# A change to a kernel

A Trainium2 kernel in Tile. Each change is traced through the code before it is run; then its result is given, and at the end why.

## The inputs

From the reference program:

~~~python
D_MODEL = 1024
BATCH = 1
SEQ = 1024
DEPTH = 1
N_HEADS = 8
HEAD_DIM = 64
ATT_WIDTH = N_HEADS * HEAD_DIM
PATTERNS = ((128, 1), (512, 4), (2048, 16))
SSM_GROUPS = 16
SSM_GROUP_CH = 16
SSM_WIDTH = SSM_GROUPS * SSM_GROUP_CH
SSM_STATE = 64
D_FF = 2048
CONV_W = 3
IN_WIDTH = 3 * ATT_WIDTH + SSM_WIDTH + 2 * D_MODEL
EPS = 1e-6
NEG_INF = -1e30
CHUNK = 128
A_GROUPS = 8
A_WIDTH = 512
A_HEAD = A_WIDTH // A_GROUPS
B_WIDTH = 512
CONV_WIDTH = 3
C_WIDTH = 512
POOL_WINDOWS = (2, 4, 8, 16)
C_GROUP = C_WIDTH // len(POOL_WINDOWS)
IN_TOTAL = 3 * A_WIDTH + 4 * B_WIDTH + 2 * C_WIDTH + 3 * D_MODEL
RMS_EPS = 1e-6
LN_EPS = 1e-5
_first_inputs = second_inputs
_narrow_inputs = second_inputs
_drawn_inputs = setup_inputs
def setup_inputs(seed=0):
    out = dict(first_inputs(seed))
    for name, value in second_inputs(seed + 1).items():
        if name != "x":
            out[name + "_2"] = value
    return out
def setup_inputs(seed=0):
    import zlib
    import numpy as np
    out = dict(_drawn_inputs(seed))
    spreads = {}
    factors = {'g_mix': 8.0,
     'b_gate': 8.0,
     'a_re': 64.0,
     'a_im': 46.8,
     'log_dt': 55.544,
     'b_re': 64.0,
     'b_im': 57.88,
     'c_re': 64.0,
     'c_im': 58.752,
     'b_glu': 8.0,
     'g_ffn': 5.034,
     'b_conv': 7.328}
    for name, (base, spread) in spreads.items():
        noise = np.random.default_rng([zlib.crc32(name.encode()), seed]).standard_normal(out[name].shape)
        drawn = base * np.exp(spread * noise) if base else spread * noise
        out[name] = __import__('jax').numpy.asarray(drawn.astype(out[name].dtype))
    for name, factor in factors.items():
        out[name] = (out[name] * factor).astype(out[name].dtype)
    return out
~~~

## The kernel

This version passes the check below. Parts that the changes do not touch are left out, as marked.

~~~python
import math
import heapq
from contextlib import ExitStack
import numpy as np
import concourse.bass as bass
import concourse.tile as tile
from concourse import mybir
from concourse._compat import with_exitstack
F32 = mybir.dt.float32
F32R = mybir.dt.float32r
I32 = mybir.dt.int32
AF = mybir.ActivationFunctionType
ALU = mybir.AluOpType
D = 1024
S = 1024
NT = 8
EPS = 1e-6
LN_EPS = 1e-5
GC0 = 0.044715
GC1 = 0.7978845608028654
MAGIC = 12582912.0
NSLOT = 50
STRIDE = 1 << 24
TICK = 3413.33
PE0 = 900
HOLD = {"": {"vector": 60, "scalar": 300}, "lastdown": {"vector": 220, "scalar": 30}, "A_v": {"vector": 0, "scalar": 220}, "v": {"vector": 60, "scalar": 300}, "gates": {"vector": 220, "scalar": 0}, "us": {"vector": 220, "scalar": 0}, "qk": {"vector": 220, "scalar": 0}, "attn": {"vector": 60, "scalar": 300}}
LEAD = 300
NLATE = 3
FILLS = (10, 1, 3, 1, 3, 3, 3, 3, 3, 2, 3, 4, 4, 4, 4, 4, 0, 5, 1, 3, 3, 4, 4, 4, 4, 4, 4, 4, 4, 0, 2, 4, 2, 2, 2, 2)
STAGES = (('b', 3), ('c', 4), ('a', 0), ('n', 2))
XL = "avva"
D5 = (3, 6)
X2T = 2
SB = "data"
NSTEP = 3
SA2 = 2
NADA = 4
ADS = "vvvvvvvv"
COLR = 1
ADA_LATE = 8
ADA_AT = tuple(range(30, 30))
NORM = "aavvvaav"
XS = "vpdaaeda"
NWARM = 14
NPRE = 6
NPF = 4
KEEP = 4
ATF = (0, 2, 0, 0, 0, 0, 2, 2, 2, 2)
ATP = (0, 2, 0, 0, 0, 0, 2, 2, 2, 2)
LEADO = 100
FA = 2
LEADD = 150
FLEAD = 120
FAR = ("w_down",)
UPS = list(range(16))
NRR = 6
LEADR = 120
LOPS = 5
NW2 = 9
NO = 6
WPOOL = set([0, 1, 2, 3])
_VEC = {}
_NV = 0
# ... lines 64 to 70 left out
_SSMV = {}
_NS = 0
# ... lines 73 to 78 left out
_RAW = set()
def _items():
    it = []
# ... lines 82 to 87 left out
    for n in range(8 - NLATE):
        it.append(("B", "w_in", n, 1792, 128))
    for n in (0, 4, 1, 5, 2, 6, 3, 7):
        it.append(("B", "w_in", n, 0, 128))
    for n in range(8 - NLATE, 8):
        it.append(("B", "w_in", n, 1792, 128))
    for n in range(8):
        it.append(("Y1", None, n, 0, 0))
    for h in range(2):
        for k in range(4):
            it.append(("A", "w_out", k, 512 * h, 512))
    def raw(w, n, c):
        _RAW.add(len(it))
        it.append(("B", w, n, c, 128))
    for n in UPS[:NPF]:
        raw("w_up", n, 0)
    for n in UPS:
        raw("w_up", n, 0)
        raw("w_up", n, 2048)
    for th in range(2):
        for a in range(8):
            for h in range(2):
                it.append(("A", "w_down", a, 512 * h, 512))
    o = {}
    p = 0
# ... lines 113 to 116 left out
    ps = []
# ... lines 118 to 125 left out
    ps += [(n, "u", n, "za") for n in range(4)]
    for n, a, m, b in ps[:NPRE]:
        raw("w_in_2", n, o[a])
    for i, (n, a, m, b) in enumerate(ps):
        if i == 14:
            it.append(("WP", None, 0, 0, 0))
        raw("w_in_2", n, o[a])
        raw("w_in_2", m, o[b])
    it.append(("WS", None, 0, 0, 0))
    for w in ("w_pb_2", "w_pc_2", "w_pa_2"):
        for n in range(0, 8, 2):
            it.append(("P", w, n, 0, 0))
    for h in range(2):
        for k in range(4):
            it.append(("A", "w_o_2", k, 512 * h, 512))
    return it
_ITEMS = _items()
def _item_cols(i):
    return {"A": 1024, "B": 1024, "U": 1024, "P": 1024, "Y1": 768, "WS": 1024, "WP": 512}[i[0]]
class Plan:
    def __init__(self, nc):
        self.nc = nc
        self.ops = []
        self.hist = {}
        self.tag = {}
        self.cap = {}
        self.group = {}
        self.glim = {}
        self.label = ""
        self.sub = ""
        self.after = ()
        for e in ("tensor", "vector", "scalar", "gpsimd", "sync"):
            setattr(self, e, _Engine(self, e))
    def buffers(self, pool, n):
        self.pool, self.cap["s"] = pool, n
        self.base = pool.tile([128, 1024], F32, tag="s0", name="base")
        self.dt, self.made = {}, {}
    def buffer(self, dt, group=None):
        name = f"s{len(self.dt)}"
        t = bass.AP(self.base.tensor, len(self.dt) * STRIDE, self.base.ap)
        self.tag[name], self.dt[name] = "s", dt
        if group:
            self.group[name] = group
        return t if dt == F32 else t.bitcast(dt)
    def name(self, ap):
        n = ap.tensor.name
        return f"s{ap.offset // STRIDE}" if n == self.base.tensor.name else n
    def placed(self, ap):
        if not isinstance(ap, bass.AP) or ap.tensor.name != self.base.tensor.name:
            return ap
        n = self.name(ap)
        if n not in self.made:
            self.made[n] = self.pool.tile([128, 1024], self.dt[n], tag=f"s{self.place[n]}", name=n)
        t = bass.AP(self.made[n].tensor, ap.offset % STRIDE, ap.ap)
        return t if ap.dtype == t.dtype else t.bitcast(ap.dtype)
    def own(self, t, tag, cap, group=None):
        self.tag[t.tensor.name] = tag
        self.cap[tag] = cap
        if group:
            self.group[t.tensor.name] = group
        return t
    def region(self, ap):
        name, off, dims = self.name(ap), ap.offset % STRIDE, ap.ap
        if name in self.tag and dims[0][0]:
            pitch = dims[0][0]
            p0, c0 = divmod(off, pitch)
            c1 = c0 + 1 + sum(s * (n - 1) for s, n in dims[1:])
            if self.tag[name] in ("mm", "tr"):
                return name, 0, 128, 0, 1024
            return name, p0, p0 + dims[0][1], c0, c1
        return name, 0, 1, off, off + 1 + sum(s * (n - 1) for s, n in dims)
# ... lines 197 to 228 left out
    def columns(self, rhs):
        n = math.prod(rhs.shape[1:])
        return n if rhs.dtype == F32R else 4 * n
# ... lines 232 to 258 left out
    def shared(self, method, kw):
        a = [kw.get("in0"), kw.get("in1")]
        return method in ("tensor_tensor", "scalar_tensor_tensor") and all(
            x is not None and self.tag.get(self.name(x), "s") not in ("mm", "tr") for x in a)
# ... lines 263 to 285 left out
        early = {g: np.zeros(n, np.int32) for g in self.cap}
# ... lines 287 to 411 left out
        return sorted(range(n), key=lambda i: (start[i], i))
    def issue(self):
        for i in self.schedule():
            eng, method, args, kw = self.ops[i][:4]
            args, kw = [self.placed(a) for a in args], {k: self.placed(a) for k, a in kw.items()}
            hook(getattr(getattr(self.nc, eng), method)(*args, **kw), self.ops[i][7] + f"|{self.start[i]:.0f}|{i}")
class _Engine:
    def __init__(self, plan, eng):
        self._plan, self._eng = plan, eng
    def __getattr__(self, method):
        return lambda *a, **k: self._plan.add(self._eng, method, a, k)
def hook(ins, label):
    pass
@with_exitstack
def kernel_body(ctx: ExitStack, tc: tile.TileContext, x, wts, wada, vecs, rows, ssmv, wglu, ttab, iden,
# ... lines 427 to 429 left out
    slots = ctx.enter_context(tc.tile_pool(name="slots", bufs=1))
    nc.buffers(slots, NSLOT)
    cst = ctx.enter_context(tc.tile_pool(name="cst", bufs=1))
    sm = ctx.enter_context(tc.tile_pool(name="sm", bufs=24))
    mmp = ctx.enter_context(tc.tile_pool(name="mmp", bufs=2, space=bass.MemoryType.PSUM))
    trp = ctx.enter_context(tc.tile_pool(name="trp", bufs=4, space=bass.MemoryType.PSUM))
    dram = ctx.enter_context(tc.tile_pool(name="dram", bufs=1, space=bass.MemoryType.DRAM))
    uid = [0]
    nc.glim = {"r": 5, "w": 14, "rr": NRR, "w2": NW2, "o": NO}
    def nm(p):
        uid[0] += 1
        return f"{p}{uid[0]}"
    def slot(p, dt=F32, group=None):
        return nc.buffer(dt, group)
    def raw(g="r"):
        return slot("r", group=g)
    def small(w=8, dt=F32):
        return nc.own(sm.tile([128, w], dt, tag=f"sm{w}", name=nm("sm")), f"sm{w}", 24)
    def mm_ps():
        return nc.own(mmp.tile([128, 1024], F32, tag="mm", name=nm("mm")), "mm", 2)
    def tr_ps():
        return nc.own(trp.tile([128, 512], F32, tag="tr", name=nm("tr")), "tr", 4)
    def dump(key, ap):
        if key in dbg:
            t = nc.gpsimd.dma_start(out=dbg[key], in_=ap)
    vt = nc.own(cst.tile([128, _NV], F32, name="vt"), "cst", 99)
    idn = nc.own(cst.tile([128, 128], F32, name="idn"), "cst", 99)
    ones = nc.own(cst.tile([128, 128], F32, name="ones"), "cst", 99)
    onesr = nc.own(cst.tile([128, 128], F32R, name="onesr"), "cst", 99)
    hb = nc.own(cst.tile([128, 32], F32, name="hb"), "cst", 99)
    mod = nc.own(cst.tile([128, 32], F32, name="mod"), "cst", 99)
    ra2 = nc.own(cst.tile([128, 8], F32, name="ra2"), "cst", 99)
    half = nc.own(cst.tile([128, 2], F32, name="half"), "cst", 99)
    mod1 = nc.own(cst.tile([128, 16], F32, name="mod1"), "cst", 99)
    def vec(n, i=0, w=1):
        o, _ = _VEC[n]
        return vt[:, o + i:o + i + w]
    def dtile(p, n, dt=F32):
        return [dram.tile([128, 1024], dt, name=f"{p}{i}") for i in range(n)]
    v_d = dram.tile([1024, 1024], F32R, name="v_d")
    ga_d = dtile("ga_d", 8)
    gs_d = dtile("gs_d", 8)
    ssm_d = dtile("ssm_d", 4, F32R)
    gt_d = dtile("gt_d", 2)
    h_d = dtile("h_d", 8)
    x2_d = dtile("x2_d", 8)
    o1_d = dtile("o1_d", max(NPF, NPRE))
    f_d = dtile("f_d", 16)
    bb_d = dtile("bb_d", 4)
    cc_d = dtile("cc_d", 4)
    vq_d = dram.tile([128, 4096], F32, name="vq_d")
    g2_d = [dtile(f"g2{i}_d", 8) for i in range(3)]
    def load(o, i, eng=None, lead=LEAD):
        n = len(nc.ops) - lead
        nc.after = (n,) if n > 0 else ()
        (eng or nc.gpsimd).dma_start(out=o, in_=i)
        nc.after = ()
    def load_in(o, i):
        load(o, i, nc.sync)
    def mm(ps, l, r, start, stop):
        nc.tensor.matmul(out=ps, lhsT=l, rhs=r, start=start, stop=stop)
    def act(o, i, f, scale=1.0, bias=0.0, acc=None):
        kw = {}
        if acc is not None:
            kw["accum_out"] = acc
        nc.scalar.activation(out=o, in_=i, func=f, scale=scale, bias=bias, **kw)
    def acopy(o, i, scale=1.0):
        nc.scalar.activation(out=o, in_=i, func=AF.Copy, scale=scale)
    def tt(o, a, b, op):
        nc.vector.tensor_tensor(out=o, in0=a, in1=b, op=op)
    def ts(o, a, s1, s2, op0, op1=None):
        if op1 is None:
            nc.vector.tensor_scalar(out=o, in0=a, scalar1=s1, scalar2=None, op0=op0)
        else:
            nc.vector.tensor_scalar(out=o, in0=a, scalar1=s1, scalar2=s2, op0=op0, op1=op1)
    def stt(o, a, s, b, op0, op1):
        nc.vector.scalar_tensor_tensor(out=o, in0=a, scalar=s, in1=b, op0=op0, op1=op1)
    def f32(ap):
        return ap.bitcast(F32)
    def split(hi, lo, src, scale=None, eng=None):
        if scale is None:
            nc.scalar.copy(out=hi, in_=src)
            (eng or nc.vector).tensor_tensor(out=lo, in0=src, in1=f32(hi), op=ALU.subtract)
        else:
            acopy(hi, src, scale)
            stt(lo, src, scale, f32(hi), ALU.mult, ALU.subtract)
    def rsq(v, h, w):
        y = small(w)
        t = small(w)
        ts(y.bitcast(I32), v.bitcast(I32), 1, None, ALU.logical_shift_right)
        ts(y.bitcast(I32), y.bitcast(I32), -1, 0x5F3759DF, ALU.mult, ALU.add)
        for _ in range(3):
            tt(t, y, y, ALU.mult)
            tt(t, t, h, ALU.mult)
            stt(y, t, 1.5, y, ALU.add, ALU.mult)
        return y
    class Stream:
        def __init__(self, ra, sa):
            self.i = self.d = self.s = 0
            self.ra, self.sa = ra, sa
            self.raw, self.sp = {}, {}
            self.on_pool = WPOOL | set(range(46, 50))
        def dma_to(self, j):
            while self.d <= min(j, len(_ITEMS) - 1):
                late = self.d in _RAW
                t = raw("rr" if late else "r")
                w = _item_cols(_ITEMS[self.d])
                n = len(nc.ops) - (LEADR if late else LEADD)
                nc.after = (n,) if (late or _ITEMS[self.d][1] in FAR) and n > 0 else ()
                nc.sync.dma_start(out=t[:, :w], in_=wts[self.d][:, :w])
                nc.after = ()
                self.raw[self.d] = t
                self.d += 1
        def split_to(self, j):
            while self.s <= min(j, len(_ITEMS) - 1):
                it = _ITEMS[self.s]
                if self.s in _RAW:
                    self.s += 1
                    continue
                self.dma_to(self.s)
                r = self.raw.pop(self.s)
                w = _item_cols(it)
                if it[0] == "WS":
                    rv = r.rearrange("p (g t) -> p g t", g=8)
                    nc.gpsimd.affine_select(out=rv, in_=rv, pattern=[[0, 8], [1, 128]], compare_op=ALU.is_ge,
                                            fill=0.0, base=0, channel_multiplier=-1)
                hi, lo = slot("wh", F32R, group="w"), slot("wl", F32R, group="w")
                nc.scalar.copy(out=hi[:, :w], in_=r[:, :w])
                e = nc.gpsimd if self.s in self.on_pool else nc.vector
                e.tensor_tensor(out=lo[:, :w], in0=r[:, :w], in1=f32(hi[:, :w]), op=ALU.subtract)
                self.sp[self.s] = (hi, lo)
                self.s += 1
        def take(self):
            self.dma_to(self.i + self.ra)
            r = self.raw.pop(self.i)
            self.i += 1
            self.s = max(self.s, self.i)
            return r
        def get(self):
            self.dma_to(self.i + self.ra)
            self.split_to(self.i + self.sa)
            r = self.sp.pop(self.i)
            self.i += 1
            return r
    st = Stream(0, 0)
    def kview(w, k, n):
        return w.rearrange("p (k n) -> p k n", k=k)
    class Act:
        def __init__(self):
            self.full = {}
            self.half = {}
        def get(self, k, t0, t1):
            if k in self.full:
                h, l = self.full[k]
                return h[:, t0:t1], l[:, t0:t1]
            th = t0 // 512
            t = self.half[k, th]
            a, b = t0 - 512 * th, t1 - 512 * th
            return t[:, 0, a:b], t[:, 1, a:b]
    def mmB(ps, w, a, nk, ths=(0, 1)):
        for k in range(nk):
            wh, wl = w(k)
            f, l = k == 0, k == nk - 1
            xs = {th: a.get(k, 512 * th, 512 * th + 512) for th in ths}
            o = {th: ps[:, 512 * th:512 * th + 512] if len(ths) > 1 else ps for th in ths}
            for th in ths:
                mm(o[th], wh, xs[th][0], f, False)
            for th in ths:
                mm(o[th], wh, xs[th][1], False, False)
            for th in ths:
                mm(o[th], wl, xs[th][0], False, l)
    def wB(item):
        h, l = item
        hv, lv = kview(h, 8, 128), kview(l, 8, 128)
        return lambda k: (hv[:, k, :], lv[:, k, :])
    def mmA(ps, xs, ws):
        n = len(xs)
        for k in range(n):
            (xh, xl), (wh, wl) = xs[k], ws[k]
            mm(ps, xh, wh, k == 0, False)
            mm(ps, xh, wl, False, False)
            mm(ps, xl, wh, False, k == n - 1)
    def wA1(item):
        h, l = item
        hv, lv = kview(h, 2, 512), kview(l, 2, 512)
        return [(hv[:, k, :], lv[:, k, :]) for k in range(2)]
    def wA(items):
        return [p for i in items for p in wA1(i)]
    class Seven:
        def __init__(self, nk):
            self.nk, self.p = nk, {}
        def first(self, k, p):
            h, l = slot("sh", F32R), slot("sl", F32R)
            split(h, l, p)
            self.put(k, ("a11", "a12"), h, l)
        def put(self, k, names, h, l):
            for i, n in enumerate(names):
                self.p[n, k] = h[:, 512 * i:512 * i + 512], l[:, 512 * i:512 * i + 512]
        def rest(self, ps, qs):
            lo = lambda t: t[:, 0:512]
            hi = lambda t: t[:, 512:1024]
            ns = [slot("ns") for _ in ps]
            def put(name, k, src, e):
                t = slot("sb", F32R)
                split(lo(t), hi(t), src, None, e)
                self.p[name, k] = lo(t), hi(t)
            v, g = nc.vector, nc.gpsimd
            ks = range(self.nk)
            for k in ks:
# ... lines 639 to 642 left out
                put("s2", k, hi(n), v)
                g.tensor_tensor(out=lo(q), in0=lo(p), in1=lo(q), op=ALU.subtract)
            for k in ks:
                yield
                put("s3", k, lo(qs[k]), g if k < 2 else v)
            for k in ks:
                yield
                put("s1", k, lo(ns[k]), v)
                g.tensor_tensor(out=hi(ps[k]), in0=hi(ps[k]), in1=hi(ns[k]), op=ALU.subtract)
            for k in ks:
                yield
                put("a22", k, hi(qs[k]), v)
            for k in ks:
                yield
                put("s4", k, hi(ps[k]), g)
    class Weights:
        def __init__(self, nk, order):
            self.h, self.w, self.got = 128 * nk, {}, {}
            self.made = self.used = 0
            self.gen = self.make(order)
        def operand(self, key, src):
            h = self.h
            t = slot("wb", F32R, group="w2")
            split(t[:, 0:h], t[:, 512:512 + h], src)
            self.w[key] = t[:, 0:h], t[:, 512:512 + h]
            self.made += 1
        def make(self, order):
            h = self.h
            def pool(o, a, b, op):
                nc.gpsimd.tensor_tensor(out=o, in0=a, in1=b, op=op)
            raws = {}
            for what, key in order:
                if what == "item":
                    self.got[key] = st.get()
                    continue
                if what in ("pair", "early0", "late"):
                    r1 = raws[key] = st.take()
                else:
                    r1 = raws.pop(key)
                b11, b21 = r1[:, 0:h], r1[:, h:2 * h]
                if what == "early1":
                    self.operand((key, "b21"), b21)
                    yield
                    continue
                if what != "late":
                    self.operand((key, "b11"), b11)
                    yield
                    if what == "early0":
                        continue
                r2 = st.take()
                b12, b22 = r2[:, 0:h], r2[:, h:2 * h]
                pool(b12, b22, b12, ALU.subtract)
                pool(b11, b12, b11, ALU.add)
                self.operand((key, "t2"), b11)
                yield
                if what == "pair":
                    self.operand((key, "b21"), b21)
                    yield
                self.operand((key, "t3"), b12)
                yield
                pool(b12, b22, b11, ALU.subtract)
                self.operand((key, "t1"), b12)
                yield
                pool(b21, b21, b11, ALU.subtract)
                self.operand((key, "t4"), b21)
                yield
                self.operand((key, "b22"), b22)
                raws.pop(key)
                yield
        def pop(self, key):
            self.used += 1
            while self.made < self.used + LOPS and next(self.gen, 0) is None:
                pass
            return self.w.pop(key)
    def product(X, W, key, ps, a, b, on):
        wh, wl = W.pop((key, b))
        kw = {"skip_group_check": True} if on else {}
        for k in range(X.nk):
            xh, xl = X.p[a, k]
            c = slice(128 * k, 128 * k + 128)
            for i, (l_, r_) in enumerate(((wh, xh), (wh, xl), (wl, xh))):
                nc.tensor.matmul(out=ps, lhsT=l_[:, c], rhs=r_, start=not on and not k and not i,
                                 stop=k == X.nk - 1 and i == 2, **kw)
    def halves(X, W, key):
        o1 = slot("o1", group="o")
        pa = tr_ps()
        product(X, W, key, pa, "a11", "b11", False)
        nc.scalar.copy(out=o1[:, 512:1024], in_=pa)
        yield o1
        product(X, W, key, pa, "a12", "b21", True)
        nc.scalar.copy(out=o1[:, 0:512], in_=pa)
    def first_halves(X, W, keys, d, keep):
        r, last = [], None
        out = self_out[0] = []
        def close(i, g):
            next(g, None)
            if i >= keep:
                nc.gpsimd.dma_start(out=d[i], in_=r[i])
                out.append(d[i])
            else:
                out.append(r[i])
        for i, key in enumerate(keys):
# ... lines 745 to 754 left out
    def turn(early_, at, rest):
        for n in at:
            for _ in range(n):
                next(early_, None)
            next(rest, None)
        for _ in rest:
            pass
        for _ in early_:
            pass
        return self_out[0]
    def fetch_half(pre, i):
        if len(pre) > i and pre[i].tensor.name not in nc.tag and pre[i].tensor.name != nc.base.tensor.name:
            o = slot("o1", group="o")
            load(o, pre[i], nc.sync, LEADO)
            pre[i] = o
    def early(n):
        o = []
        for i in range(n):
            o += [("early0", i)] + [("early1", i - 1)] * (i > 0)
        return o + [("early1", n - 1)]
    def seven(X, W, key, o1=None):
# ... lines 776 to 796 left out
    def sumsq(junk, src, acc):
        act(junk, src, AF.Square, acc=acc)
    def rstd_of(ss, w, eps=EPS, scale=1.0 / D):
        v, h = small(w), small(w)
        ts(v, ss, scale, eps, ALU.mult, ALU.add)
        ts(h, ss, -0.5 * scale, -0.5 * eps, ALU.mult, ALU.add)
        return rsq(v, h, w)
    def tr_evac(srcs, k, oh, ol, gm, sh=None, style="v"):
        ps = tr_ps()
# ... lines 806 to 824 left out
    MOD = {"gt1": 2, "sc2": 3, "sh2": 4, "gt2": 5}
    cact = nc.own(cst.tile([128, 8], F32, name="cact"), "cst", 99)
# ... lines 827 to 840 left out
    def ada_col1(sec, o, bias):
        a = ada_acc.pop(sec)
        ps = tr_ps()
        for j in range(8):
            mm(ps[:, j:j + 1], a[:, 128 * j:128 * j + 128], ones[:, 0:1], True, True)
        tt(o, ps[:, 0:8], vec(bias, 0, 8), ALU.add)
    def ada_sum(sec):
        a = ada_acc.pop(sec)
        h, l = slot("ah", F32R), slot("al", F32R)
        split(h, l, a)
        for j in range(2):
            c = slice(512 * j, 512 * j + 512)
            ps = tr_ps()
            mm(ps, onesr, h[:, c], True, False)
            mm(ps, onesr, l[:, c], False, True)
            yield j, c, ps
    def ada_col(sec, o, bias):
        if not COLR:
            return ada_col1(sec, o, bias)
        t = slot("ac").rearrange("p (k n) -> p k n", k=8)
        for j, _, ps in ada_sum(sec):
            tt(t[:, 4 * j:4 * j + 4, :], ps.rearrange("p (k n) -> p k n", k=4),
               idn.rearrange("p (o n) -> p o n", o=1).to_broadcast([128, 4, 128]), ALU.mult)
        nc.vector.tensor_reduce(out=o, in_=t, op=ALU.add, axis=mybir.AxisListType.X)
        tt(o, o, vec(bias, 0, 8), ALU.add)
    def ada_row(sec, i):
        b = slot("br")
        load_in(b, rows[i].partition_broadcast(128))
        for _, c, ps in ada_sum(sec):
            tt(b[:, c], ps, b[:, c], ALU.add)
        nc.gpsimd.dma_start(out=gt_d[i], in_=b)
# ... lines 872 to 877 left out
        def s_(n, i=0, w=8):
            o, _ = _SSMV[n]
            return sv[:, o + i:o + i + w]
        def T():
            return small(8)
        def op2(a, b, op):
            o = T()
            tt(o, a, b, op)
            return o
        def mul(a, b):
            return op2(a, b, ALU.mult)
        def add(a, b):
            return op2(a, b, ALU.add)
        def sub(a, b):
            return op2(a, b, ALU.subtract)
        def lin(a, s1, s2):
            o = T()
            ts(o, a, s1, s2, ALU.mult, ALU.add)
            return o
        def fma(a, s, b):
            o = T()
            stt(o, a, s, b, ALU.mult, ALU.add)
            return o
        def rnd(a, s):
            o = T()
            ts(o, a, s, MAGIC, ALU.mult, ALU.add)
            ts(o, o, MAGIC, None, ALU.subtract)
            return o
        def pow2(n):
            o = T()
            ts(o, n, MAGIC + 127.0, None, ALU.add)
            ts(o.bitcast(I32), o.bitcast(I32), 23, None, ALU.logical_shift_left)
            return o
# ... lines 911 to 976 left out
        def cmul(o, a, b):
            t1 = mul(pre(a), pre(b))
            t2 = mul(pim(a), pim(b))
            tt(pre(o), t1, t2, ALU.subtract)
            t1 = mul(pre(a), pim(b))
            t2 = mul(pim(a), pre(b))
            tt(pim(o), t1, t2, ALU.add)
# ... lines 984 to 1012 left out
        def spread(ap):
            return ap.rearrange("p a (o c) -> p a o c", o=1).to_broadcast([128, 8, 8, 16])
# ... lines 1015 to 1020 left out
        def pdb(h):
            return pdv[:, h].rearrange("p a (s o) -> p a s o", o=1).to_broadcast([128, 8, 8, 16])
# ... lines 1023 to 1034 left out
        def pab(h):
            return pav[:, h].rearrange("p a (s o) -> p a s o", o=1).to_broadcast([128, 8, 8, 16])
# ... lines 1037 to 1075 left out
        for src, dst in ((wer, wtr), (wei, wti)):
# ... lines 1077 to 1118 left out
            def at(v, m, i0):
                return v.rearrange("p a (i m) -> p a i m", m=2 * d)[:, :, i0:i0 + w, m]
# ... lines 1121 to 1195 left out
    def gelu2(o, ps, t, view=lambda a: a):
        w = ps.shape[-1]
        a, b = t[:, 0:w], t[:, 512:512 + w]
        act(a, ps, AF.Square)
        ts(a, a, GC0, 1.0, ALU.mult, ALU.add)
        tt(a, a, ps, ALU.mult)
        act(b, a, AF.Tanh, scale=GC1)
        stt(o, view(b), 1.0, view(ps), ALU.add, ALU.mult)
# ... lines 1204 to 1218 left out
    NV = 6
    AHEAD = 4
    XB = "eaepadee"
    XC = "vpaappda"
    MERGE = "000111010120212012022212"
    MERGE = MERGE + "2" * (8 - MERGE.count("2"))
    AFT = 1
# ... lines 1226 to 1229 left out
    DMA = "m0 x0 x2 w0 m1 x4 m2 w1 m3 x6".split()
    AD = ('vvmmvmma', 'mvvvvvvm')
    XN = ('va', 'av', 'av', 'vv')
    TOK = ((0, 4), (4, 6), (6, 8))
    def x_load(t0, t1):
        for t in range(t0, t1):
            a = slot("x")
            nc.sync.dma_start(out=a, in_=x[128 * t:128 * t + 128, :])
            xt.append(a)
# ... lines 1239 to 1254 left out
    def mod1_load(k):
        m1_raw[k] = [slot("r"), slot("r")]
        for i in range(2):
            nc.sync.dma_start(out=m1_raw[k][i], in_=wada[2 * k + i])
# ... lines 1259 to 1285 left out
        ps = tr_ps()
# ... lines 1287 to 1290 left out
    def x_tr(k, g, style):
        nc.sub = f"tr{k}.{g}"
        if g == 0:
            u.full[k] = (slot("uh", F32R), slot("ul", F32R))
        t0, t1 = TOK[g]
        uh, ul = (t[:, 128 * t0:128 * t1] for t in u.full[k])
        tr_evac(xt[t0:t1], k, uh, ul, gm1[:, k:k + 1], m1[:, k, 1:2], style)
    ada_q = [(s_, k) for s_ in ("gt1", "sc2", "sh2", "gt2") for k in range(8)]
    def ada_more(n):
        for _ in range(n):
# ... lines 1301 to 1343 left out
    st.sp[0] = (h, l)
    st.s = 1
# ... lines 1346 to 1365 left out
        for _ in range(AHEAD if (k, g) == (0, 0) else 1):
# ... lines 1367 to 1390 left out
    st.sa = 2
    xs = []
    for gh in range(2):
        ps = mm_ps()
# ... lines 1395 to 1408 left out
    def ssm_step():
        next(ssm, None)
# ... lines 1411 to 1413 left out
        for th in range(2):
# ... lines 1415 to 1439 left out
    for _ in ssm:
        pass
    nc.label = "qk"
    st.sa = 0
# ... lines 1444 to 1446 left out
        for th in range(2):
# ... lines 1448 to 1472 left out
    def fill_gen():
        for n in (1, 5, 2, 6, 3, 7):
            yield from qk_gen(n)
        for n in range(8 - NLATE, 8):
            yield from gate_gen(ga_d, 0, n)
    for n in (0, 4):
        for _ in qk_gen(n):
# ... lines 1480 to 1483 left out
    def load_v(hp):
        if hp < 4:
            vv[hp] = []
            for q in range(2):
                a = slot("vv", F32R).rearrange("p (t c) -> p t c", t=4)
                load(a, v_d[512 * q:512 * q + 512, 256 * hp:256 * hp + 256].rearrange("(t p) c -> p t c", p=128))
                vv[hp].append(a)
# ... lines 1491 to 1498 left out
    def load_t(h):
        if h < 8:
            ttile[h] = slot("tt")
            load_in(ttile[h], ttab[h])
# ... lines 1503 to 1532 left out
    def st_a2(h, qp):
        for j, (p, den, w) in enumerate(p_t[h, qp]):
            rd = small(1)
            nc.vector.reciprocal(out=rd, in_=den)
            by = NORM[w // 128 - 1]
            if by == "a":
                act(p[:, :w], p[:, :w], AF.Identity, scale=rd)
            elif by == "v":
                ts(p[:, :w], p[:, :w], rd, None, ALU.mult)
            else:
                nc.gpsimd.tensor_tensor(out=p[:, :w], in0=p[:, :w], in1=rd.to_broadcast([128, w]), op=ALU.mult)
    def st_b(h, qp):
        (pa, _, _), (pb, _, _) = p_t.pop((h, qp))
# ... lines 1546 to 1574 left out
        ps = tr_ps()[:, 0:256]
# ... lines 1576 to 1607 left out
        for _ in range(FILLS[i] if i < len(FILLS) else 0):
            next(fill, None)
    for _ in fill:
        pass
    st.sa = 2
# ... lines 1613 to 1618 left out
    for k in range(2):
        hi, lo = slot("sh", F32R), slot("sl", F32R)
        load(hi, ssm_d[2 * k])
        load(lo, ssm_d[2 * k + 1])
        sa.full[k] = (hi, lo)
    gts = {}
    def load_g(n):
        if n < 8:
            gts[n] = (slot("ga"), slot("gs"))
            load(gts[n][0], ga_d[n])
            load(gts[n][1], gs_d[n])
    load_g(0)
    me = Act()
    for n in range(8):
        load_g(n + 1)
        h, l = st.get()
        hv, lv = kview(h[:, :768], 6, 128), kview(l[:, :768], 6, 128)
        pa = mm_ps()
        mmB(pa, lambda k: (hv[:, k, :], lv[:, k, :]), att, 4)
        pb = mm_ps()
        mmB(pb, lambda k: (hv[:, 4 + k, :], lv[:, 4 + k, :]), sa, 2)
        g1, g2 = gts.pop(n)
        stt(g1, g1, 1.0, pa, ALU.add, ALU.mult)
        stt(g2, g2, 1.0, pb, ALU.add, ALU.mult)
        tt(g1, g1, g2, ALU.add)
        hi, lo = slot("mh", F32R), slot("ml", F32R)
        split(hi, lo, g1, 0.5)
        dump(f"m{n}", g1)
        me.full[n] = (hi, lo)
# ... lines 1648 to 1652 left out
    def load_x(src, t, c):
        if t < NT:
            xh[t] = slot("xr")
            (load_in if src is xsrc else load)(xh[t][:, 0:512], src(t)[:, 512 * c:512 * c + 512])
    xsrc = lambda t: x[128 * t:128 * t + 128, :]
    def proj_half(a, c, src, dst, row):
        w = wA([st.get() for _ in range(4)])
        load_x(src, 0, c)
        load_x(src, 1, c)
        for t in range(NT):
            load_x(src, t + 2, c)
            o = dst(t)
            xr = xh.pop(t)
            xs = [a.get(k, 128 * t, 128 * t + 128) for k in range(8)]
            if row is None and c and t == NT - 1:
                for c_ in (slice(0, 256), slice(256, 512)):
                    ps = tr_ps()[:, 0:256]
                    mmA(ps, xs, [(h[:, c_], l[:, c_]) for h, l in w])
                    stt(o[:, c_], xr[:, c_], ra2[:, t:t + 1], ps, ALU.mult, ALU.add)
                yield t
                continue
            ps = tr_ps()
            mmA(ps, xs, w)
            if row is None:
                stt(o, xr[:, 0:512], ra2[:, t:t + 1], ps, ALU.mult, ALU.add)
            else:
                tt(o, ps, row[:, 512 * c:512 * c + 512], ALU.mult)
                tt(o, o, xr[:, 0:512], ALU.add)
            yield t
    ha = [slot("ha") for _ in range(4)]
    sqA = small(8)
    hA = lambda t: ha[t // 2][:, 512 * (t % 2):512 * (t % 2) + 512]
    for t in proj_half(me, 0, xsrc, hA, rowt):
        nc.gpsimd.dma_start(out=h_d[t][:, 0:512], in_=hA(t))
        sumsq(slot("jk")[:, 0:512], hA(t), sqA[:, t:t + 1])
    hb_t = {}
    xn = {}
    X, xq, xq2 = Seven(4), {}, {}
    def hB(t):
        hb_t[t] = slot("hb")
        return hb_t[t][:, 512:1024]
    def half_tr(th, k, gm, sh):
        s_ = slot("xq")
        for j, kk in enumerate((k, k + 4)):
            ps = tr_ps()
            for i in range(4):
                nc.tensor.transpose(out=ps[:, 128 * i:128 * i + 128], in_=xn[4 * th + i][:, 128 * kk:128 * kk + 128],
                                    identity=idn)
            o = s_[:, 512 * j:512 * j + 512]
            if j and sh is None:
                ts(o, ps, gm(kk), None, ALU.mult)
            elif j:
                ts(o, ps, gm(kk), sh(kk), ALU.mult, ALU.add)
            elif sh is None:
                act(o, ps, AF.Identity, scale=gm(kk))
            else:
                act(o, ps, AF.Identity, scale=gm(kk), bias=sh(kk))
        if th == 0:
            xq[k] = s_
            X.first(k, s_)
        else:
            xq2[k] = s_
    def u2_tr(th, k):
        half_tr(th, k, lambda i: gm2[:, i:i + 1], lambda i: sh2[:, i:i + 1])
    sq = None
    for t in proj_half(me, 1, xsrc, hB, rowt):
        if t % 4 == 0:
            sq = small(4)
        b = hb_t[t]
        nc.gpsimd.dma_start(out=h_d[t][:, 512:1024], in_=b[:, 512:1024])
        j = t % 4
        sumsq(slot("jk")[:, 0:512], b[:, 512:1024], sq[:, j:j + 1])
        if j == 3:
            tt(sq, sq, sqA[:, t - 3:t + 1], ALU.add)
            r = rstd_of(sq, 4)
            for jj in range(4):
                tt_ = t - 3 + jj
                xn[tt_] = hb_t.pop(tt_)
                act(xn[tt_][:, 0:512], hA(tt_), AF.Identity, scale=r[:, jj:jj + 1])
                ts(xn[tt_][:, 512:1024], xn[tt_][:, 512:1024], r[:, jj:jj + 1], None, ALU.mult)
        if t in (4, 5, 6, 7):
            u2_tr(0, t - 4)
    del me, rowt
    nc.label = "ffn"
    st.sa = 0
    W = Weights(4, early(NPF) + [("late", i) for i in range(NPF)] + [("pair", i) for i in range(NPF, 16)])
    def second_half():
        for k in range(4):
            yield
            u2_tr(1, k)
        yield from X.rest([xq[k] for k in range(4)], [xq2[k] for k in range(4)])
    pre = turn(first_halves(X, W, range(NPF), o1_d, KEEP), ATF, second_half())
    xn.clear()
    xq.clear()
    xq2.clear()
    for i, n in enumerate(UPS):
        fetch_half(pre, 0)
        pa, pv = seven(X, W, i, pre.pop(0) if pre else None)
        cv, th = slot("cv"), slot("th")
        wc = lambda j: vec("w_conv", 16 * j + n)
# ... lines 1753 to 1755 left out
        act(th, cv, AF.Tanh, scale=0.5)
# ... lines 1757 to 1763 left out
    st.sa = 2
# ... lines 1765 to 1767 left out
    hld, ft = {}, {}
    def u3_tr(th, k):
        half_tr(th, k, lambda i: vec("norm_g_2", i), None)
    fr = {}
    def load_f(m):
        if m < 16:
            fr[m] = slot("fr")
            for i in range(2):
                load(fr[m][:, 512 * i:512 * i + 512], f_d[2 * (m % 8) + i][:, 512 * (m // 8):512 * (m // 8) + 512],
                     nc.sync, FLEAD)
    def split_f(m):
        if m < 16:
            r = fr.pop(m)
            for i in range(2):
                t = ft[2 * (m % 8) + i, m // 8] = slot("f", F32R)
                split(t[:, 0:512], t[:, 512:1024], r[:, 512 * i:512 * i + 512])
    def load_h(t):
        if t < NT:
            hld[t] = slot("hl")
            load(hld[t], h_d[t])
    def down_mm(ps, ks, w, t, th):
        c = 128 * (t % 4)
        for k, (wh, wl) in zip(ks, w):
            f = ft[k, th]
            xh_, xl_ = f[:, c:c + 128], f[:, 512 + c:640 + c]
            mm(ps, xh_, wh, k == 0, False)
            mm(ps, xh_, wl, False, False)
            mm(ps, xl_, wh, False, k == 15)
    st.ra = 3
    st.split_to(st.i)
    st.dma_to(st.i + 3)
    for m in range(FA):
        load_f(m)
    for m in range(FA - 1):
        split_f(m)
    for th in range(2):
        full = [mm_ps(), mm_ps()]
        a, b = full
        pt = [[a[:, 0:512], a[:, 512:1024]], [b[:, 0:512], b[:, 512:1024]]] + [[tr_ps(), tr_ps()] for _ in range(2)]
        for c in range(7):
            w = [wA1(st.get()) for _ in range(2)]
            load_f(8 * th + c + FA)
            split_f(8 * th + c + FA - 1)
            for i in range(2):
                k = 2 * c + i
                for j in range(4):
                    for hf in range(2):
                        down_mm(pt[j][hf], (k,), w[hf][i:i + 1], j, th)
                ft.pop((k, th))
        w = [wA1(st.get()) for _ in range(2)]
        sq = small(8)
        if th:
            nc.label = "lastdown"
        else:
            load(g2r, gt_d[1])
            ts(g2r, g2r, 0.5, None, ALU.mult)
            load_in(gfr, rows[2].partition_broadcast(128))
        for n in (0, 1):
            load_h(4 * th + n)
        load_f(8 * th + 7 + FA)
        split_f(8 * th + 7 + FA - 1)
        for j in range(4):
            t = 4 * th + j
            for hf in range(2):
                down_mm(pt[j][hf], (14, 15), w[hf], t, th)
            if j < 2:
# ... lines 1834 to 1857 left out
            nc.gpsimd.dma_start(out=x2_d[4 * th + jj], in_=a)
            if XL[jj] == "a":
                act(n_, a, AF.Identity, scale=rb[:, jj:jj + 1])
            else:
                ts(n_, a, rb[:, jj:jj + 1], None, ALU.mult)
            xn[4 * th + jj] = n_
        if th == 0:
            for k in range(4):
                u3_tr(0, k)
    del g2r, gfr, w, pt, full, a, b
    st.ra = 0
    ft.clear()
    NP = 30
    st.sa = 0
    W = Weights(4, early(NPRE) + [("late", i) for i in range(NPRE)]
                + [("pair", i) for i in range(NPRE, 14)] + [("item", "wp")] + [("pair", i) for i in range(14, NP)])
    def second_half():
        for k in range(4):
            yield
            u3_tr(1, k)
        yield from X.rest([xq[k] for k in range(4)], [xq2[k] for k in range(4)])
    pre = turn(first_halves(X, W, range(NPRE), o1_d, KEEP), ATP, second_half())
    xn.clear()
    xq.clear()
    xq2.clear()
    keys = iter(range(NP))
    def pair():
        fetch_half(pre, 0)
        return seven(X, W, next(keys), pre.pop(0) if pre else None)
    def silu2(x_):
        t = slot("sz")
        act(t, x_, AF.Tanh, scale=0.5)
        stt(x_, t, 1.0, x_, ALU.add, ALU.mult)
    def gelu2s(x_):
        a_ = slot("ge")
        act(a_, x_, AF.Square)
        ts(a_, a_, GC0, 1.0, ALU.mult, ALU.add)
        tt(a_, a_, x_, ALU.mult)
        act(a_, a_, AF.Tanh, scale=GC1)
        stt(x_, a_, 1.0, x_, ALU.add, ALU.mult)
    def gate_pairs(gd):
        for n in range(0, 8, 2):
            for j, g in enumerate(pair()):
                act(g, g, AF.Tanh, scale=0.5)
                nc.gpsimd.dma_start(out=gd[n + j], in_=g)
# ... lines 1903 to 1906 left out
    for _ in range(2):
# ... lines 1908 to 1964 left out
    for _ in ln:
# ... lines 1966 to 1986 left out
        for th in range(2):
# ... lines 1988 to 2006 left out
    st.sa = SA2
    def spilled(src):
        a = Act()
        for k in range(4):
            f = slot("sf")
            load_in(f, src[k])
            hi, lo = slot("bh", F32R), slot("bl", F32R)
            split(hi, lo, f)
            a.full[k] = (hi, lo)
        return a
# ... lines 2017 to 2039 left out
        for th in range(2):
# ... lines 2041 to 2051 left out
    late = []
    def gated(a, gd, last, mid=None):
        g2 = {}
        def gate_in(n):
            if n < 8:
                g2[n] = slot("g2")
                load_in(g2[n], gd[n])
# ... lines 2059 to 2118 left out
def _pack(inp):
# ... lines 2120 to 2123 left out
    for i, (kind, src, a, c, w) in enumerate(_ITEMS):
# ... lines 2125 to 2148 left out
    cols = {
# ... lines 2150 to 2154 left out
        "inv_cnt": np.tile((1.0 / np.arange(1, 17)).astype(f), (128, 1)),
# ... lines 2156 to 2162 left out
    sc = {
# ... lines 2164 to 2168 left out
        "dmask": dm, "d_skip": np.tile(l0("d_skip"), (128, 1)),
# ... lines 2170 to 2179 left out
def kernel(**inputs):
# ... lines 2181 to 2185 left out
    for name, a in _pack(inputs).items():
        a = np.ascontiguousarray(a)
        arrays[f"in_{name}_dram"] = a
        args.append(nc.dram_tensor(f"in_{name}_dram", a.shape, mybir.dt.from_np(a.dtype), kind="ExternalInput").ap())
    args.append(nc.dram_tensor("out_0_dram", (S, D), F32, kind="ExternalOutput").ap())
# ... lines 2191 to 2195 left out
~~~

## The check

Each version is built for the chip and then run in the instruction-level simulator with its race detector on. The run must end, and the outputs must be finite and agree with the reference within bounds. A version can fail by a data race, a semaphore race, a deadlock, NaN or inf, wrong values, a read of memory that it has not written, or a refusal by the build. The simulator fills memory that was never written with NaN and refuses most reads of bytes that still belong to an earlier tile. Tile gives a tile its slot at its first write; tiles of one tag take their slots in the order in which the code first writes them, while other ready work may be reordered; a deadlock over slots is found when the kernel is built.

## Change 1, to the kernel above

~~~diff
--- before.py
+++ after.py
@@ -45,16 +45,22 @@
 NPRE = 6
 NPF = 4
 KEEP = 4
+LATE = ("t2", "t3", "t1", "t4", "b22")
+LEADS = 150
+STY = 1
+STO = 1
+STD = 3
 ATF = (0, 2, 0, 0, 0, 0, 2, 2, 2, 2)
 ATP = (0, 2, 0, 0, 0, 0, 2, 2, 2, 2)
 LEADO = 100
 FA = 2
+NB2 = 3
 LEADD = 150
 FLEAD = 120
 FAR = ("w_down",)
 UPS = list(range(16))
 NRR = 6
-LEADR = 120
+LEADR = 140
 LOPS = 5
 NW2 = 9
 NO = 6
@@ -101,7 +107,7 @@
         it.append(("B", w, n, c, 128))
     for n in UPS[:NPF]:
         raw("w_up", n, 0)
-    for n in UPS:
+    for n in UPS[NPF:]:
         raw("w_up", n, 0)
         raw("w_up", n, 2048)
     for th in range(2):
@@ -129,8 +135,9 @@
     for i, (n, a, m, b) in enumerate(ps):
         if i == 14:
             it.append(("WP", None, 0, 0, 0))
-        raw("w_in_2", n, o[a])
-        raw("w_in_2", m, o[b])
+        if i >= NPRE:
+            raw("w_in_2", n, o[a])
+            raw("w_in_2", m, o[b])
     it.append(("WS", None, 0, 0, 0))
     for w in ("w_pb_2", "w_pc_2", "w_pa_2"):
         for n in range(0, 8, 2):
@@ -138,8 +145,15 @@
     for h in range(2):
         for k in range(4):
             it.append(("A", "w_o_2", k, 512 * h, 512))
-    return it
-_ITEMS = _items()
+    k = len(it)
+    for n in UPS[:NPF]:
+        it.append(("B", "w_up", n, 0, 128))
+        it.append(("B", "w_up", n, 2048, 128))
+    for n, a, m, b in ps[:NPRE]:
+        it.append(("B", "w_in_2", n, o[a], 128))
+        it.append(("B", "w_in_2", m, o[b], 128))
+    return it, k
+_ITEMS, _NITEM = _items()
 def _item_cols(i):
     return {"A": 1024, "B": 1024, "U": 1024, "P": 1024, "Y1": 768, "WS": 1024, "WP": 512}[i[0]]
 class Plan:
@@ -435,7 +449,7 @@
     trp = ctx.enter_context(tc.tile_pool(name="trp", bufs=4, space=bass.MemoryType.PSUM))
     dram = ctx.enter_context(tc.tile_pool(name="dram", bufs=1, space=bass.MemoryType.DRAM))
     uid = [0]
-    nc.glim = {"r": 5, "w": 14, "rr": NRR, "w2": NW2, "o": NO}
+    nc.glim = {"ps": 6, "r": 5, "w": 14, "rr": NRR, "w2": NW2, "o": NO}
     def nm(p):
         uid[0] += 1
         return f"{p}{uid[0]}"
@@ -474,6 +488,7 @@
     h_d = dtile("h_d", 8)
     x2_d = dtile("x2_d", 8)
     o1_d = dtile("o1_d", max(NPF, NPRE))
+    wd_d = [{n: dram.tile([128, 1024], F32R, name=f"wd{i}_{n}") for n in LATE} for i in range(NPF + NPRE)]
     f_d = dtile("f_d", 16)
     bb_d = dtile("bb_d", 4)
     cc_d = dtile("cc_d", 4)
@@ -530,7 +545,7 @@
             self.raw, self.sp = {}, {}
             self.on_pool = WPOOL | set(range(46, 50))
         def dma_to(self, j):
-            while self.d <= min(j, len(_ITEMS) - 1):
+            while self.d <= min(j, _NITEM - 1):
                 late = self.d in _RAW
                 t = raw("rr" if late else "r")
                 w = _item_cols(_ITEMS[self.d])
@@ -541,7 +556,7 @@
                 self.raw[self.d] = t
                 self.d += 1
         def split_to(self, j):
-            while self.s <= min(j, len(_ITEMS) - 1):
+            while self.s <= min(j, _NITEM - 1):
                 it = _ITEMS[self.s]
                 if self.s in _RAW:
                     self.s += 1
@@ -656,8 +671,8 @@
                 yield
                 put("s4", k, hi(ps[k]), g)
     class Weights:
-        def __init__(self, nk, order):
-            self.h, self.w, self.got = 128 * nk, {}, {}
+        def __init__(self, nk, order, base):
+            self.h, self.w, self.got, self.base = 128 * nk, {}, {}, base
             self.made = self.used = 0
             self.gen = self.make(order)
         def operand(self, key, src):
@@ -668,6 +683,11 @@
             self.made += 1
         def make(self, order):
             h = self.h
+            def fetch(key, name):
+                t = slot("wb", F32R, group="w2")
+                load(f32(t), f32(wd_d[self.base + key][name]), nc.sync, LEADS)
+                self.w[key, name] = t[:, 0:h], t[:, 512:512 + h]
+                self.made += 1
             def pool(o, a, b, op):
                 nc.gpsimd.tensor_tensor(out=o, in0=a, in1=b, op=op)
             raws = {}
@@ -675,7 +695,12 @@
                 if what == "item":
                     self.got[key] = st.get()
                     continue
-                if what in ("pair", "early0", "late"):
+                if what == "stored":
+                    for name in LATE:
+                        fetch(key, name)
+                        yield
+                    continue
+                if what in ("pair", "early0"):
                     r1 = raws[key] = st.take()
                 else:
                     r1 = raws.pop(key)
@@ -684,20 +709,18 @@
                     self.operand((key, "b21"), b21)
                     yield
                     continue
-                if what != "late":
-                    self.operand((key, "b11"), b11)
-                    yield
-                    if what == "early0":
-                        continue
+                self.operand((key, "b11"), b11)
+                yield
+                if what == "early0":
+                    continue
                 r2 = st.take()
                 b12, b22 = r2[:, 0:h], r2[:, h:2 * h]
                 pool(b12, b22, b12, ALU.subtract)
                 pool(b11, b12, b11, ALU.add)
                 self.operand((key, "t2"), b11)
                 yield
-                if what == "pair":
-                    self.operand((key, "b21"), b21)
-                    yield
+                self.operand((key, "b21"), b21)
+                yield
                 self.operand((key, "t3"), b12)
                 yield
                 pool(b12, b22, b11, ALU.subtract)
@@ -714,6 +737,31 @@
             while self.made < self.used + LOPS and next(self.gen, 0) is None:
                 pass
             return self.w.pop(key)
+    def store(keys):
+        for key in keys:
+            r = [slot("r", group="ps") for _ in range(2)]
+            for i in range(2):
+                load(r[i], wts[_NITEM + 2 * key + i], nc.sync, LEADS)
+            (b11, b21), (b12, b22) = ((t[:, 0:512], t[:, 512:1024]) for t in r)
+            def put(name, src):
+                t = slot("ws", F32R, group="ps")
+                split(t[:, 0:512], t[:, 512:1024], src)
+                nc.gpsimd.dma_start(out=wd_d[key][name], in_=t)
+            tt(b12, b22, b12, ALU.subtract)
+            tt(b11, b12, b11, ALU.add)
+            yield
+            put("t2", b11)
+            yield
+            put("t3", b12)
+            yield
+            tt(b12, b22, b11, ALU.subtract)
+            put("t1", b12)
+            yield
+            tt(b21, b21, b11, ALU.subtract)
+            put("t4", b21)
+            yield
+            put("b22", b22)
+            yield
     def product(X, W, key, ps, a, b, on):
         wh, wl = W.pop((key, b))
         kw = {"skip_group_check": True} if on else {}
@@ -1629,7 +1677,10 @@
             load(gts[n][1], gs_d[n])
     load_g(0)
     me = Act()
+    stored = store(range(NPF))
     for n in range(8):
+        for _ in range(STY):
+            next(stored, None)
         load_g(n + 1)
         h, l = st.get()
         hv, lv = kview(h[:, :768], 6, 128), kview(l[:, :768], 6, 128)
@@ -1683,6 +1734,8 @@
     sqA = small(8)
     hA = lambda t: ha[t // 2][:, 512 * (t % 2):512 * (t % 2) + 512]
     for t in proj_half(me, 0, xsrc, hA, rowt):
+        for _ in range(STO):
+            next(stored, None)
         nc.gpsimd.dma_start(out=h_d[t][:, 0:512], in_=hA(t))
         sumsq(slot("jk")[:, 0:512], hA(t), sqA[:, t:t + 1])
     hb_t = {}
@@ -1716,6 +1769,8 @@
         half_tr(th, k, lambda i: gm2[:, i:i + 1], lambda i: sh2[:, i:i + 1])
     sq = None
     for t in proj_half(me, 1, xsrc, hB, rowt):
+        for _ in range(STO if t < 7 else 99):
+            next(stored, None)
         if t % 4 == 0:
             sq = small(4)
         b = hb_t[t]
@@ -1735,7 +1790,7 @@
     del me, rowt
     nc.label = "ffn"
     st.sa = 0
-    W = Weights(4, early(NPF) + [("late", i) for i in range(NPF)] + [("pair", i) for i in range(NPF, 16)])
+    W = Weights(4, early(NPF) + [("stored", i) for i in range(NPF)] + [("pair", i) for i in range(NPF, 16)], 0)
     def second_half():
         for k in range(4):
             yield
@@ -1800,20 +1855,39 @@
         load_f(m)
     for m in range(FA - 1):
         split_f(m)
+    stored = store(range(NPF, NPF + NPRE))
     for th in range(2):
         full = [mm_ps(), mm_ps()]
         a, b = full
-        pt = [[a[:, 0:512], a[:, 512:1024]], [b[:, 0:512], b[:, 512:1024]]] + [[tr_ps(), tr_ps()] for _ in range(2)]
-        for c in range(7):
-            w = [wA1(st.get()) for _ in range(2)]
-            load_f(8 * th + c + FA)
-            split_f(8 * th + c + FA - 1)
+        pt = [[a[:, 0:512], a[:, 512:1024]], [b[:, 0:512], b[:, 512:1024]]]
+        ws = {}
+        def part(c, js):
+            if c not in ws:
+                ws[c] = [wA1(st.get()) for _ in range(2)]
+                load_f(8 * th + c + FA)
+                split_f(8 * th + c + FA - 1)
             for i in range(2):
-                k = 2 * c + i
-                for j in range(4):
+                for j in js:
                     for hf in range(2):
-                        down_mm(pt[j][hf], (k,), w[hf][i:i + 1], j, th)
-                ft.pop((k, th))
+                        down_mm(pt[j][hf], (2 * c + i,), ws[c][hf][i:i + 1], j, th)
+        for c in range(NB2 * th):
+            part(c, (0, 1))
+        if th:
+            for k in range(4):
+                u3_tr(0, k)
+        pt += [[tr_ps(), tr_ps()] for _ in range(2)]
+        for c in range(NB2 * th):
+            part(c, (2, 3))
+            ws.pop(c)
+            for i in range(2):
+                ft.pop((2 * c + i, th))
+        for c in range(NB2 * th, 7):
+            for _ in range(STD if c > 1 else 0):
+                next(stored, None)
+            part(c, range(4))
+            ws.pop(c)
+            for i in range(2):
+                ft.pop((2 * c + i, th))
         w = [wA1(st.get()) for _ in range(2)]
         sq = small(8)
         if th:
@@ -1861,16 +1935,13 @@
             else:
                 ts(n_, a, rb[:, jj:jj + 1], None, ALU.mult)
             xn[4 * th + jj] = n_
-        if th == 0:
-            for k in range(4):
-                u3_tr(0, k)
     del g2r, gfr, w, pt, full, a, b
     st.ra = 0
     ft.clear()
     NP = 30
     st.sa = 0
-    W = Weights(4, early(NPRE) + [("late", i) for i in range(NPRE)]
-                + [("pair", i) for i in range(NPRE, 14)] + [("item", "wp")] + [("pair", i) for i in range(14, NP)])
+    W = Weights(4, early(NPRE) + [("stored", i) for i in range(NPRE)]
+                + [("pair", i) for i in range(NPRE, 14)] + [("item", "wp")] + [("pair", i) for i in range(14, NP)], NPF)
     def second_half():
         for k in range(4):
             yield
~~~

### Trace

1. The diff, hunk by hunk.
   - Constants: `LATE` (five names), `LEADS = 150`, `STY = 1`, `STO = 1`, `STD = 3`, `NB2 = 3`; `LEADR` goes from 120 to 140.
   - `_items`: the second visit to the first `NPF` w_up pairs and the first `NPRE` w_in_2 pairs leaves the stream; those pairs are appended after index `_NITEM`.
   - `glim` gains `"ps": 6`. The new DRAM tiles `wd_d[0..9][name]` are [128, 1024] F32R.
   - `dma_to` and `split_to` are bounded by `_NITEM`.
   - `Weights` gains `base`, `fetch` and the order word "stored"; "late" is gone.
   - New generator `store(keys)`: loads two `ps` slots, makes five operands, writes them to `wd_d`.
   - `stored = store(range(NPF))` is stepped in the Y1 loop and in both `proj_half` loops.
   - The down projection: `part`, `ws`, a late `pt +=` for the tr tiles, `u3_tr(0, k)` moved into th = 1, and a second `stored`.
   - The second `Weights` uses "stored" with base `NPF`.

2. Stream counts. The w_up raws are now 4 + 12·2 = 28. `early(4)` makes 4 takes, "stored" none, and the "pair" entries 4..15 make 24: 28. The w_in_2 raws are 6 + 24·2 = 54, and `early(6)` with 24 pairs takes 6 + 48 = 54. "WP" still goes in at i == 14, matching `("item", "wp")` between pair 13 and pair 14. The counts agree.

3. Do the appended items match what `store` loads? Key 0 reads `wts[_NITEM + 0]` and `wts[_NITEM + 1]`, which are w_up columns 0 and 2048 of `UPS[0]`. Key 3 ends at offset 7. Key 4 reads offsets 8 and 9, the first `ps` pair; key 9 reads 18 and 19, the sixth. `_pack` is partly left out; the printed part enumerates `_ITEMS`, and the new entries have the same five fields and kind "B".

4. Arithmetic in `store`. `tt(b12, b22, b12, ALU.subtract)` then `tt(b11, b12, b11, ALU.add)` repeat the two `pool` calls of `make`; t2 is b11, t3 is b12, t1 is b22 − b11, t4 is b21 − b11, and b22 is itself. Each overwrite follows its reader in program order on tracked tiles. `split(t[:, 0:512], t[:, 512:1024], src)` puts hi and lo where `fetch` takes `t[:, 0:h]` and `t[:, 512:512 + h]`, with h = 512.

5. Is the DMA of F32R legal on the sync queue? The DMA page of the Trainium skill ties casting to the GpSimd queue and says a float32r destination always casts. `load(f32(t), f32(wd_d[self.base + key][name]), nc.sync, LEADS)` views both sides as F32, so nothing casts. The store goes out on `nc.gpsimd.dma_start`, where a cast is allowed, and its values were already rounded by `split`. Whether the builder objects to an F32R matmul operand filled through an F32 view is not something the Trainium skill says.

6. First `stored`, run by hand. For one key the yields are: after the loads and two `tt`; after t2; after t3; after t1; after t4; after b22. That is 6 `next` calls per key, so 4 keys need 24. The Y1 loop gives 8, `proj_half(me, 0, ...)` gives 8, and `proj_half(me, 1, ...)` gives 7 for t = 0..6: 23 in all. At t = 7, `range(STO if t < 7 else 99)` gives 99 more. Everything in `wd_d[0..3]` is written before the first `Weights`; that drain finishes the job.

7. Down projection, PSUM. Tag mm holds two tiles of 4 KiB per partition, four banks; tag tr holds four tiles of one bank. For th = 1, `part(c, (0, 1))` with c = 0, 1, 2 touches only the mm tiles; `u3_tr(0, k)` then takes and frees eight tr tiles; then `pt +=` takes four. Each bank's first matmul has `k == 0` as start and its last has `k == 15` as stop, with j = 2, 3 beginning at c = 0 later. `u3_tr(0, k)` reads `xn[0..3]`, set by the tail of th = 0. No bank is shared by two live groups.

8. Does holding `ws` for c = 0..2 deadlock on group "w"? Six items hold 12 slots, and `st.sa = 2` brings splits of two more items, 16 against a limit of 14. If the limit is strict, the split of the last item waits for the release of item 0, whose last readers are in `part(0, (2, 3))`. Those need the tr tiles and `u3_tr(0, k)`, neither of which needs the waiting item. There is no cycle in the printed dependences; `schedule` is left out.

9. `ws`, `ft` and Python names. For th = 1 the entries c = 0..2 are popped after the second part, and `range(3, 7)` handles the rest. Gets per th are 7·2 + 2 = 16, as before, and `load_f`/`split_f` run once per c in the same order. `del ... pt` is legal although `part` closes over it, since `part` is not called afterwards.

10. Second `stored`: is it finished when the second `Weights` reads it? `store(range(NPF, NPF + NPRE))` covers keys 4..9, six keys, so 36 `next` calls are needed. The only stepping is
    `for _ in range(STD if c > 1 else 0): next(stored, None)` inside `for c in range(NB2 * th, 7)`.
    At th = 0, c runs 0..6 and c = 2..6 count: 5·3 = 15. At th = 1, c runs 3..6: 4·3 = 12. The total is 27.
    Calls 1..24 complete keys 4, 5, 6 and 7. Call 25 loads key 8 and does its two `tt`, call 26 puts t2, call 27 puts t3. Key 8 never gets t1, t4 or b22, and key 9 gets nothing.

11. Is there a drain elsewhere? After the loop the new code has `del g2r, ...`, `st.ra = 0`, `ft.clear()`, `NP = 30` and the second `Weights`, with no step of `stored`. The left-out lines 1834 to 1857 belong to the old version, which has no `stored`, and the line numbers of the hunks (1820 to 1894, then 1861 to 1935) keep the same offset of 74, so nothing was inserted there. The generator is simply abandoned at 27 of 36.

12. Who reads the missing tiles? `("stored", i) for i in range(NPRE)` with base 4 runs `fetch(key, name)` for keys 0..5 over all of `LATE`. Key 4 reads `wd_d[8]["t1"]`, `["t4"]` and `["b22"]`; key 5 reads all five tiles of `wd_d[9]`. The generator must pass these to reach the "pair" entries from 6 on, so the eight loads are always issued. No other line writes `wd_d`, and each is its own DRAM tile, so no write exists on any schedule.

13. Weighing. The stream counts, the layout of stored operands, the first `stored`, the PSUM order and the "w" group close on printed lines. The fault of steps 10 to 12 holds on every schedule: eight DRAM tiles are loaded without ever being written. The expected first failure is that read of unwritten memory, met at the `fetch` loads; NaN further on would be only its consequence.

Verdict before the run: it reads memory that it has not written, or goes out of bounds (chance of passing: 4 in 100).

### Result

The version produced NaN or inf.

~~~text
NonfiniteError: wd8_t1_169 has 131072 nan elements, 100%
~~~

## Trying a fix

Steps 10 to 12 found this fault: `wd8_t1_169` is `wd_d[8]["t1"]`, and 131072 = 128·1024 NaN elements is the whole tile. A repair must supply the nine missing steps before the second `Weights`; a drain there does not depend on `STD`.

~~~diff
--- before.py
+++ after.py
@@ -1939,4 +1939,6 @@
     st.ra = 0
     ft.clear()
+    for _ in stored:
+        pass
     NP = 30
     st.sa = 0
~~~

The drain runs calls 28 to 36, so t1, t4 and b22 of key 8 and all five tiles of key 9 are written before any `fetch` names them. The new risk is slot pressure: key 9 adds two raw and five `ws` buffers under the `ps` limit of 6, at a point where `ft` is already released. The left-out `schedule` could still refuse the order, or a later fault could show, but neither seems likely. Chance of passing: 88 in 100.

The patched version passed the check.

The run confirms that the nine remaining calls complete the stored operands; the patched version was not run on a chip. The patch cures the fault: every tile that `fetch` names now has a write before it in the code. It gives up part of the spread, since those nine steps follow the down loop in the code. The try's "must" was too strict about the place: it is enough that each missing write precedes, in the code, the `fetch` that reads it. The first `stored` already has its drain at t = 7 and needs no mending.

## Why change 1 failed

The rule is the code's: each `wd_d` tile that is read needs a prior write, and no ordering of a load can supply one. Before the change nothing had to be counted: "late" made these operands inside `Weights`, and `pop` stepped that generator on demand. A chip would meet the fault too: the loads would take whatever those DRAM bytes held and give wrong weights (not run).

The trace in hindsight. Step 10 decided it, and steps 11 and 12 carried it to the tiles that no line writes; these three hold. Step 13 and the verdict had the right fault but the wrong form: they expected a report of unwritten memory, with NaN only further on, while the run reported NaN in the unwritten tile itself.

The patched version passed, so the F32 view question of step 5 was no obstacle and the slot cycle asked about in step 8 did not appear. Step 3 leaned on the left-out `_pack`, step 8 on `schedule`, and step 2 on an unprinted length of `ps`. Step 13 was therefore also wrong to say that the stream counts and the "w" group close on printed lines.

To carry over. When work is spread through a generator that a loop steps a fixed number of times, multiply trips by steps per trip and compare with the `next` calls needed, for each instance separately; where they fall short, check for a drain before the first read of what is missing, as the first `stored` had at t = 7 and the second did not.
